# A change to a kernel

A Trainium2 kernel in raw Bass. Each change is traced through the code before it is run; then its result is given, and at the end why.

## The inputs

From the reference program:

~~~python
D_MODEL = 1024
BATCH = 1
SEQ = 512
DEPTH = 2
GRID_W = 64
CTX_LEN = 256
D_FF = 4 * D_MODEL
N_MOD = 6
MLA_HEADS = 8
QK_NOPE = 64
QK_ROPE = 32
QK_DIM = QK_NOPE + QK_ROPE
V_DIM = 64
MLA_WIDTH = MLA_HEADS * V_DIM
Q_LORA = 256
KV_LORA = 128
AXIS_DIM = QK_ROPE // 2
ROPE_THETA = 10000.0
Q_BLOCK = 128
SM_SCALE = 1.0 / math.sqrt(QK_DIM)
CONF_WIDTH = 256
CONF_K = 31
SC_WIDTH = 256
SC_K = 3
MIX_WIDTH = MLA_WIDTH + CONF_WIDTH + SC_WIDTH
Q_END = Q_LORA
KV_START = Q_END
KV_END = KV_START + KV_LORA
ROPE_END = KV_END + QK_ROPE
CONF_END = ROPE_END + 2 * CONF_WIDTH
IN_WIDTH = CONF_END + 3 * SC_WIDTH
EPS = 1e-6
DEPTH_2 = 1
HEAD_DIM = 64
ROPE_DIMS = HEAD_DIM // 4
ROPE_THETA_2 = 500000.0
NORM_EPS = 1e-6
NEG_INF = -1e30
NSA_HEADS = 8
NSA_KV_GROUPS = 2
NSA_Q_PER_KV = NSA_HEADS // NSA_KV_GROUPS
CMP_BLOCK = 32
CMP_STRIDE = 16
CMP_HIDDEN = 256
SLC_BLOCK = 64
SLC_TOPN = 16
FORCE_SCORE = 1e3
WIN = 512
NSA_QBLOCK = 64
DIL_PATTERNS = ((128, 1), (512, 4), (2048, 16))
def setup_inputs(seed=0):
    out = dict(first_inputs(seed))
    for name, value in second_inputs(seed + 1).items():
        if name != "x":
            out[name + "_2"] = value
    return out
def setup_inputs(seed=0):
    import zlib
    import numpy as np
    out = dict(_drawn_inputs(seed))
    spreads = {}
    factors = {'g_q': 4.124,
     'conf_dw_b': 3.534,
     'conf_ln_b': 4.733,
     'norm1_g_2': 4.546,
     'nsa_q_norm_2': 8.0,
     'nsa_k_norm_2': 8.0,
     'cmp_pe_k_2': 6.522,
     'dil_q_norm_2': 8.0,
     'dil_k_norm_2': 8.0,
     'cmp_pe_v_2': 6.922,
     'norm2_g_2': 8.0}
    for name, (base, spread) in spreads.items():
        noise = np.random.default_rng([zlib.crc32(name.encode()), seed]).standard_normal(out[name].shape)
        drawn = base * np.exp(spread * noise) if base else spread * noise
        out[name] = __import__('jax').numpy.asarray(drawn.astype(out[name].dtype))
    for name, factor in factors.items():
        out[name] = (out[name] * factor).astype(out[name].dtype)
    return out
~~~

## The kernel

This version passes the check below. Parts that the changes do not touch are left out, as marked.

~~~python
from contextlib import ExitStack
import numpy as np
import concourse.bass as bass
from concourse import mybir
ALU = mybir.AluOpType
ACT = mybir.ActivationFunctionType
AX = mybir.AxisListType
F32 = mybir.dt.float32
FR = mybir.dt.float32r
U32 = mybir.dt.uint32
EPS = 1e-6
NEG = -1e30
# ... lines 13 to 34 left out
PART_OF = {event: part for part, events in {
# ... lines 36 to 70 left out
class Signal:
    def __init__(self, sem, step):
        self.sem, self.step, self.value, self.at = sem, step, 0, {}
# ... lines 74 to 76 left out
class Engine:
    def __init__(self, k, e):
        self.k, self.e, self.seen, self.recent, self.split_to = k, e, {}, None, -1
    def wait_ge(self, name, key):
        if self.k.counting:
            return
        part = PART_OF.get(name, name)
        s = self.k.signals[part]
        value = s.at[name, key]
        if self.seen.get(part, 0) < value:
            self.seen[part] = value
            self.e.wait_ge(s.sem, value)
    def done(self, name, key, step=1):
        part = PART_OF.get(name, name)
        s = self.k.signals.get(part)
        if s is None:
            s = self.k.signals[part] = Signal(self.k.nc.alloc_semaphore(f"s_{part}"), step)
        s.value += step
        assert self.k.counting or s.at[name, key] == s.value, (name, key)
        s.at[name, key] = s.value
        if step == 1:
            self.recent = (name, key)
        return s.sem, step
    def landed(self, name, key=0):
        return self.done(name, key, 16)
# ... lines 102 to 107 left out
class Ring:
    def __init__(self, bufs):
        self.bufs, self.at = bufs, {}
# ... lines 111 to 113 left out
    def take(self, eng, key, *ends):
        i, before = self.free.pop(0)
        for end in before:
            eng.wait_ge(*end)
        self.at[key] = self.bufs[i]
        if ends:
            self.free.append((i, ends))
        else:
            self.held[key] = i
        return self.bufs[i]
    def give(self, key, *ends):
        self.free.append((self.held.pop(key), ends))
    def of(self, key):
        return self.at.get(key, self.bufs[0])
class Linear:
    def __init__(self, name, nslab, K, ncol, segs, hh, hl, ready, ends, side=1, order=None, lat=None, view=None):
        self.name, self.nslab, self.K, self.ncol, self.hh, self.hl = name, nslab, K, ncol, hh, hl
        self.segs = segs if callable(segs) else lambda c: segs
        self.ready, self.ends, self.side, self.order = ready, ends, side, order or list(range(K))
        self.lat, self.view = lat, view or (lambda buf, kk, z: buf[:, kk, z])
        self.per = ncol // 128
        self.n = nslab * self.per
        self.end = ("chunk", (name, self.n - 1))
    def groups(self):
        c = 0
        while c < self.n:
            g = list(range(c, c + (self.side if c == 0 else 1)))
# ... lines 141 to 146 left out
class Room:
    def __init__(self, nc, at):
        self.nc, self.at = nc, at
    def tensor(self, name, shape, dt=F32):
# ... lines 151 to 153 left out
        t = self.nc.alloc_sbuf_tensor_at(name, shape, dt, offset=self.at)
        self.at += (size + 31) // 32 * 32
        return t
def memory(k, nc, io):
    base = Room(nc, (nc.sbuf_base + 63) // 64 * 64)
    new = base.tensor
    k.X = new("X", [128, 8, 768])
    y_at = base.at
    k.Y = new("Y", [128, 8, 768])
    k.stage = [new(f"stage{i}", [128, SLAB]) for i in range(2)]
    at = base.at
    k.WH = [new(f"WH{i}", [128, SLAB], FR) for i in range(2)]
    k.WL = [new(f"WL{i}", [128, SLAB], FR) for i in range(2)]
    ta_at = base.at
    k.ta = [new(f"TA{i}", [128, 768]) for i in range(2)]
    k.WKV = nc.alloc_sbuf_tensor_at("WKV", [128, 1024], F32, offset=base.at)
# ... lines 170 to 173 left out
    k.ones = new("ones", [128, 128])
# ... lines 175 to 177 left out
    r = Room(nc, base.at)
    new = r.tensor
    k.cols = [new(f"cols{i}", [128, 165]) for i in range(2)]
    k.MODs = [new(f"MODs{i}", [128, 48, 2]) for i in range(2)]
    k.mrow = [new(f"mrow{i}", [128, 256]) for i in range(2)]
# ... lines 183 to 196 stand in the diff
    k.AHm = nc.alloc_sbuf_tensor_at("AHm", [128, 4, 768], FR, offset=r.at)
    k.ALm = nc.alloc_sbuf_tensor_at("ALm", [128, 4, 768], FR, offset=r.at + 12288)
    h = Room(nc, z.at)
    k.HH = h.tensor("HH", [128, 8, 768], FR)
    k.HL = h.tensor("HL", [128, 8, 768], FR)
# ... lines 202 to 212 stand in the diff
    k.MX = new("MX", [128, 2, 64])
    k.ACC = new("ACC", [128, UW - 32])
    k.fold = new("fold", [128, 64])
    s = Room(nc, base.at)
    new = s.tensor
    k.HH2 = new("HH2", [128, 8, 512], FR)
    k.HL2 = new("HL2", [128, 8, 512], FR)
    after_h2 = s.at
    k.cosN = new("cosN", [128, 512])
    k.sinN = new("sinN", [128, 512])
    k.rotN = new("rotN", [128, 128])
    k.bones = new("bones", [128, 128])
    k.ob = [new(f"OB{i}", [128, 512])[:, :] for i in range(2)] + [t[:, 0:512] for t in k.td]
    new = Room(nc, s.at).tensor
# ... lines 227 to 234 left out
    k.cosC = new("cosC", [128, 32])
    k.sinC = new("sinC", [128, 32])
# ... lines 237 to 255 left out
    new = Room(nc, s.at).tensor
# ... lines 257 to 262 left out
    new = Room(nc, s.at).tensor
# ... lines 264 to 268 left out
def peer_memory(k, nc, at, ta_at, y_at, yflat):
    def put(name, shape, offset, dt=F32):
        return nc.alloc_sbuf_tensor_at(name, shape, dt, offset=offset)
    hp_at, lp_at, g_at = at, at + 16384, at + 32768
# ... lines 273 to 278 left out
    new = Room(nc, ga_at + 6144).tensor
# ... lines 280 to 313 left out
    k.ub = [put(f"UB{i}", [128, 1024], o) for i, o in enumerate((y_at, lp_at + 12288, qp3_at, td_at))]
    new = Room(nc, late_at).tensor
# ... lines 316 to 448 left out
        for kk in range(8):
# ... lines 450 to 459 left out
        mm = pe.e.transpose(p[:, 512 + 128 * j:640 + 128 * j], k.mrow[mod_turn(l, s) % 2][:, 128 * j:128 * j + 128], k.ident[:, :])
# ... lines 461 to 470 left out
        before = (l, i - 2) if i >= 2 else (l - 1, i + 22)
# ... lines 472 to 478 left out
def vector_mod_close(k, dve, l, s):
# ... lines 480 to 482 left out
    dve.e.tensor_reduce(m, p[:, 512:768].rearrange("p (c g r) -> p c r g", c=2, g=4)[:, :, 0:2, :], AX.X,
                        ALU.add).then_inc(*dve.done("mod_sum", (l, s)))
    dve.wait_ge("mod_sum", (l, s))
    dve.e.tensor_tensor(
        m, m, k.cols[l][:, o:o + 2].rearrange("p (c v) -> p c v", v=1).broadcast_to([128, 2, 2]),
        ALU.add).then_inc(*dve.done("mod_set", (l, s)))
def vector_scales(k, dve, l, dst, m, g, plus):
    dve.wait_ge("mod_set", (l, 4 * m + 3))
    for v in range(2):
        dve.e.scalar_tensor_tensor(k.AB[:, dst, :, v], k.MODs[l][:, 8 * m:8 * m + 8, v], plus, k.cols[l][:, g:g + 8],
                                   ALU.add, ALU.mult).then_inc(*dve.done("scale", (l, dst, v)))
# ... lines 494 to 504 left out
        for part in parts:
# ... lines 506 to 570 left out
def vector_square_sum(k, dve, name, c, a, b):
    t, before = k.TA.of((name, c)), k.TA.of((name, c - 1))
# ... lines 573 to 575 left out
    dve.e.tensor_tensor(t[:, a:b], t[:, a:b], before[:, a:b], ALU.add).then_inc(*dve.done("sq_sum", (name, c)))
# ... lines 577 to 582 left out
        for (s0, sn) in segs:
# ... lines 584 to 591 left out
    for (s0, sn) in segs:
        mm = pe.e.matmul(p[:, s0:s0 + sn], k.ones[:, :], t[:, s0:s0 + sn], start=(c == 0), stop=(c == n - 1))
# ... lines 594 to 610 left out
def scalar_norm_split(k, act, name, n, segs, shift, hh, *free, between=None):
    for c in range(n):
        if between:
            between(k, act, c)
        for (s0, sn) in segs:
# ... lines 616 to 618 left out
            for end in free:
                act.wait_ge(*end)
# ... lines 621 to 625 left out
def vector_norm_split(k, dve, name, src, segs, scale, shift, hh, hl, *free, between=None):
    def low(c):
        t = k.TD.of((name, c))
        for (s0, sn) in segs:
# ... lines 630 to 632 left out
            for end in free:
                dve.wait_ge(*end)
# ... lines 635 to 645 left out
        for (s0, sn) in segs:
# ... lines 647 to 662 left out
        for (s0, sn) in segs:
# ... lines 664 to 669 left out
    for (s0, sn) in segs:
# ... lines 671 to 685 left out
        t, before = ring.of((kind, y, c)), ring.of((kind, y, c - 1))
# ... lines 687 to 706 left out
def tensor_moment(k, pe, y, l, c, segs):
# ... lines 708 to 710 left out
    for m, o in enumerate(MOMENTS if c > 5 else MOMENTS[0:2]):
# ... lines 712 to 714 left out
        for (s0, sn) in segs:
            v, n, z = which(s0), sn // 4, o + s0 // 4
            gain = [None, k.AB[:, 5, c, v:v + 1], k.AB[:, 3, 7, v:v + 1] if c == 7 else None][m]
            w = k.ones[:, 0:32] if gain is None else gain.broadcast_to([128, 32])
# ... lines 719 to 728 left out
        mm = pe.e.matmul(p[:, 256 * q:256 * q + n], k.ident[:, 32 * q:32 * q + 1].broadcast_to([128, 128]), t[:, o:o + n],
                         start=True, stop=True)
# ... lines 731 to 749 left out
        for (s0, sn) in segs:
# ... lines 751 to 754 left out
def vector_roots(k, dve, names, segs, slab, xx, ss):
# ... lines 756 to 767 left out
    dve.e.scalar_tensor_tensor(u, p[:, MOMENTS[2]:MOMENTS[2] + n], 2.0, u, ALU.mult, ALU.add).then_inc(*dve.done("gains", (y, 1)))
# ... lines 769 to 771 left out
    dve.e.tensor_tensor(ss[:, 0:n], u, xx[:, 0:n], ALU.add).then_inc(*dve.done("summed", y))
# ... lines 773 to 775 left out
def vector_add_norm_split(k, dve, names, slab, segs, gain, scale, shift, hh, hl, *free):
# ... lines 777 to 779 left out
    def low(c):
        u = k.TD.of((x, c))
        for (s0, sn) in segs:
            z = slice(s0, s0 + sn)
            dve.wait_ge("norm_hi", (x, c, s0))
            for end in free:
                dve.wait_ge(*end)
            i = dve.e.scalar_tensor_tensor(hl[:, c, z], u[:, z], shift(c, s0) if shift else 0.0, hh[:, c, z].bitcast(F32),
                                           ALU.add, ALU.subtract)
# ... lines 789 to 793 left out
        for (s0, sn) in segs:
# ... lines 795 to 798 left out
    def added(c):
        dve.wait_ge("norm_t", (y, c, segs[-1][0]))
        dve.e.tensor_tensor(k.X[:, c, a:b], k.X[:, c, a:b], k.TD.of((y, c))[:, a:b], ALU.add).then_inc(
# ... lines 802 to 808 left out
        for (s0, sn) in segs:
# ... lines 810 to 821 left out
def vector_norm_in_place(k, dve, name, src, segs, gain, key):
# ... lines 823 to 825 left out
    for c, s in enumerate(src):
# ... lines 827 to 831 left out
def pool_start(k, pool, io):
    pool.e.dma_start(k.ident[:, :], io["ident"]).then_inc(*pool.landed("ident"))
    pool.e.dma_start(k.ones[:, :], io["ones"]).then_inc(*pool.landed("ones"))
    for i in range(2):
# ... lines 836 to 842 stand in the diff
    dve.e.memset(k.epsc[:, :], EPS).then_inc(*dve.done("eps", 0))
    dve.e.memset(k.csil[:, :], 0.0).then_inc(*dve.done("csil_zeroed", 0))
    dve.wait_ge("eps", 0)
    for name in ("cols0", "cols1", "cols2", "cosM", "sinM", "x_lat", "x_ctx"):
        dve.wait_ge(name, 0)
    dve.wait_ge("ident", 0)
    dve.e.tensor_tensor(k.fold[:, :], k.ident[:, 0:64], k.ident[:, 64:128], ALU.add).then_inc(*dve.done("fold", 0))
# ... lines 850 to 855 left out
def vector_first_pair(k, dve, j):
# ... lines 857 to 860 left out
    for v in range(2):
        op = dve.e.scalar_tensor_tensor(k.AB[:, 0, z, v], k.MODs[0][:, 8 + 2 * j:10 + 2 * j, v], 1.0,
                                        k.cols[0][:, G_PRE + 2 * j:G_PRE + 2 * j + 2], ALU.add, ALU.mult)
# ... lines 864 to 895 left out
    for (s0, sn) in (LAT, CTX):
# ... lines 897 to 909 left out
def tensor_start(k, pe):
    name = ("x", 0)
    pe.wait_ge("ident", 0)
    pe.wait_ge("ones", 0)
    p = k.psum.take(pe, ("stat", name))
    for c in range(8):
        t = k.TD.of(("x_sq", c)) if c % 2 else k.TA.of((name, c))
        pe.wait_ge(*(("x_sq", c) if c % 2 else ("square", (name, c))))
        for (s0, sn) in (LAT, CTX):
            n, z = sn // 4, s0 // 4
            for q in range(4):
                mm = pe.e.matmul(p[32 * q:32 * q + 32, z:z + n], k.ones[:, 0:32], t[:, s0 + n * q:s0 + n * q + n],
# ... lines 922 to 931 left out
        mm = pe.e.matmul(p[:, 256 * q:256 * q + 192], k.ident[:, 32 * q:32 * q + 1].broadcast_to([128, 128]),
                         k.RS.of("xx")[:, 192:384], start=True, stop=True)
# ... lines 934 to 940 left out
    if kk in closed:
        tensor_mod_close(k, pe, 0, closed[kk])
    if kk in begun:
# ... lines 944 to 948 left out
def padded(buf, c, s0, sn):
    o = 16 if s0 == 0 else 16 + 512 + 16
    return buf[:, c, o:o + sn]
def z_event(l, kind):
    return "z_dve" if kind[0] in "ac" else "z_act", (l, kind)
# ... lines 954 to 957 left out
def tensor_z(k, pe, l):
    segs = both(l)
    for c in tensor_linear(k, pe, z_linear(k, l), None, None if l else tensor_first):
        if c == 6:
# ... lines 962 to 972 stand in the diff
    else:
        scalar_norm_split(k, act, ("x", 0), 8, [LAT, CTX], shift_of(k, 0, 0), k.HH, between=scalar_first)
    L = z_linear(k, l)
    for c in scalar_linear(k, act, L):
# ... lines 977 to 981 left out
            g = k.G2.take(act, (l, kind), ("z_dve", (l, Z_KINDS[c + 1])))
        act.wait_ge("chunk", (L.name, c))
# ... lines 984 to 990 stand in the diff
            i = act.e.activation(g[:, a:b], p[:, a:b], ACT.Sigmoid)
        elif kind[0] == "h":
# ... lines 993 to 995 left out
        i.then_inc(*act.done("z_act", (l, kind)))
# ... lines 997 to 999 left out
        if kind == "q1":
            act.wait_ge("z_act", (l, "q1"))
            scalar_square(k, act, ("kvn", l), 0, k.ZKV, 0, 768, k.ZS)
            for j in range(2):
                scalar_square(k, act, ("qn", l), j, k.ZQ[:, j, :], a, b, k.ZS)
        if kind == "g1":
            rows = [(("kvn", l), 128, [LAT, CTX], ("kv_normed", l)), (("qn", l), 256, both(l), ("q_normed", l))]
            for name, D, segs, end in rows:
                scalar_rstd_log(k, act, name, 1 if D == 128 else 2, D, segs, k.psum, end)
            for name, D, segs, end in rows:
                scalar_rstd_root(k, act, name, segs)
def vector_z(k, dve, l):
# ... lines 1012 to 1018 left out
    for i, t in enumerate((k.U, k.CH)):
# ... lines 1020 to 1025 left out
    for c in vector_linear(k, dve, L):
# ... lines 1027 to 1034 left out
        dve.wait_ge("z_act", (l, Z_KINDS[c - 1]))
        dve.wait_ge("zeroed", (l, 1))
        for (s0, sn) in L.segs(c):
            i = dve.e.tensor_tensor(padded(dst, j, s0, sn), p[:, s0:s0 + sn], g[:, s0:s0 + sn], ALU.mult)
        i.then_inc(*dve.done("z_dve", (l, kind)))
        if kind == "a1":
            col, segs = k.cols[l], both(l)
            vector_norm_in_place(k, dve, ("kvn", l), [k.ZKV[:, :]], [LAT, CTX], lambda c: col[:, G_KV + c:G_KV + c + 1],
# ... lines 1043 to 1049 stand in the diff
        units += [(h, 128 * qt, 0, 768) for qt in range(4)]
        if l == 0:
            units += [(h, 512 + 128 * qt, 512, 256) for qt in range(2)]
# ... lines 1053 to 1063 left out
def att_order(l):
    units, behind = att_units(l), att_behind(l)
    per = len(units) // 8
    scored, turned, outs, pairs, head, done = [], [], [], [], [], 0
    yield "head", (0, 0)
    for tt in range(4):
        yield "v", tt
    yield "head", (0, 1)
    yield "v", 4
    yield "v", 5
    yield "head", (0, 2)
    for n, u in enumerate(units + [None, None, None]):
# ... lines 1076 to 1079 left out
            if out % 2 == 1:
                pairs.append(out // 2)
        if u is not None:
# ... lines 1083 to 1089 stand in the diff
            yield "behind", behind.pop(0)
        if ended is not None:
            yield "pair", ended
        if len(scored) > 2 or (u is None and scored):
            yield "turn", scored[0]
            turned.append(scored.pop(0))
        if len(turned) > 1 or (u is None and turned):
            v = turned.pop(0)
# ... lines 1098 to 1117 left out
def att_last(l):
    return 640 if l == 0 else 384
def att_count(l):
    return 6 if l == 0 else 4
def tensor_att(k, pe, l):
# ... lines 1123 to 1125 left out
    for kind, u in att_order(l):
        if kind == "head":
            tensor_head(k, pe, l, *u)
        elif kind == "v":
# ... lines 1130 to 1147 stand in the diff
            pe.wait_ge("p_exp", (l, u))
            for b in range(u[3] // 128):
                mm = pe.e.transpose(p[:, 128 * b:128 * b + 128], pb[:, 128 * b:128 * b + 128], k.ident[:, :])
            mm.then_inc(*pe.done("turned", (l, u)))
        elif kind == "values":
            h, q0, k0, kn = u
            if q0 == 0:
# ... lines 1155 to 1158 left out
            for b in range(nb):
                for half in range(2):
                    t = nb * half + b
                    mm = pe.e.matmul(o[64 * half:64 * half + 64, q0:q0 + 128], k.V[:, k0 // 128 + t, 64 * h:64 * h + 64],
# ... lines 1163 to 1165 left out
            if q0 == att_last(l):
# ... lines 1167 to 1191 left out
        elif u[0] == "center":
            p = k.psum.take(pe, ("center", l), ("centered", (l, 1)))
            pe.wait_ge("conv", (l, 5))
            for (s0, sn) in segs:
                for j in range(2):
                    mm = pe.e.matmul(p[:, s0:s0 + sn], k.ones[:, :], k.Y[:, 4 + j, s0:s0 + sn], start=(j == 0), stop=(j == 1))
# ... lines 1198 to 1202 left out
            k.psum.give(("stat", (u[1], l)), ("rstd_ln", (u[1], l)))
    pe.mark(f"att{l}")
    tensor_stat(k, pe, ("att", l), 3, 4, segs)
# ... lines 1206 to 1216 stand in the diff
        pe.wait_ge("q_normed", l)
# ... lines 1218 to 1231 stand in the diff
    act.wait_ge(*z_linear(k, l).end)
    for kind, u in att_order(l):
        if kind == "v":
            act.wait_ge("v_mm", (l, u))
# ... lines 1236 to 1252 stand in the diff
            pb = k.Pb.take(act, (l, u), ("turned", (l, u)))
            act.wait_ge("row_max", (l, u))
            act.e.activation(pb[:, 0:u[3]], k.psum.of(("s", l, u))[:, 0:u[3]], ACT.Exp, bias=k.MX[:, 0, n:n + 1],
                             accum_out=k.MX[:, 1, n:n + 1]).then_inc(*act.done("p_exp", (l, u)))
        elif kind == "turn":
            ptb = k.PTb.take(act, (l, u), ("values", (l, u)))
            act.wait_ge("turned", (l, u))
# ... lines 1260 to 1282 left out
        elif u[0] == "root":
            end = ("conf_normed", (l, 1)) if u[1] == "conf" else ("branch", (l, int(u[1][2])))
            scalar_rstd(k, act, (u[1], l), 2, 256, segs, k.psum, end)
# ... lines 1286 to 1291 left out
def vector_att(k, dve, l):
# ... lines 1293 to 1297 left out
    dve.wait_ge(*z_linear(k, l).end)
    dve.wait_ge("z_act", (l, "b1"))
    if l == 0:
# ... lines 1301 to 1311 stand in the diff
            dve.e.tensor_reduce(k.MX[:, 0, m:m + 1], k.psum.of(("s", l, u))[:, 0:u[3]], AX.X, ALU.max,
                                negate=True).then_inc(*dve.done("row_max", (l, u)))
        elif kind == "out":
# ... lines 1315 to 1324 left out
        elif u[0] == "tap":
            _, i, j, t = u
            buf, taps, w0 = ((k.U, 31, CW), (k.CH, 3, SW))[i]
            src = buf[:, j, 16 + t - taps // 2:16 + t - taps // 2 + n]
            w = col[:, w0 + taps * j + t:w0 + taps * j + t + 1]
            if t == 0:
                if (i, j) != (0, 0):
                    dve.wait_ge("conv", (l, 3 + 2 * i + j))
                if i == 0:
                    op = dve.e.tensor_scalar(k.ACC[:, 0:n], src, w, col[:, DW_B + j:DW_B + j + 1], ALU.mult, ALU.add)
                else:
                    op = dve.e.tensor_scalar(k.ACC[:, 0:n], src, w, None, ALU.mult)
            else:
                dve.wait_ge("tap", (l, i, j, t - 1))
                op = dve.e.scalar_tensor_tensor(k.ACC[:, 0:n], src, w, k.ACC[:, 0:n], ALU.mult, ALU.add)
# ... lines 1340 to 1350 left out
        elif u[0] == "centered":
            dve.wait_ge("center", l)
            for j in range(2):
                dve.e.scalar_tensor_tensor(k.Y[:, 4 + j, a:b], k.psum.of(("center", l))[:, a:b], -1.0 / 256,
                                           k.Y[:, 4 + j, a:b], ALU.mult, ALU.add).then_inc(*dve.done("centered", (l, j)))
# ... lines 1356 to 1360 left out
                                           ALU.mult, ALU.mult).then_inc(*dve.done("conf_normed", (l, j)))
        elif u[0] == "branch":
            c0 = u[1]
# ... lines 1364 to 1378 stand in the diff
    pool.wait_ge(*z_linear(k, l).end)
    pool.wait_ge("norm_lo", (("x", l), 7))
    pool.e.dma_start(k.WQ[:, :, :], io["w_q_b"][l]).then_inc(*pool.landed(f"wq{l}"))
# ... lines 1382 to 1392 left out
def residual(l, part):
    return (("y", l), ("mlp", l)) if part == 0 else (("ymlp", l), ("x", l + 1))
def x_squares(k, l, part):
    return k.mrow[part] if l else k.ACC
# ... lines 1397 to 1418 left out
def scalar_mix(k, act, l):
# ... lines 1420 to 1423 left out
        for (s0, sn) in segs:
# ... lines 1425 to 1439 left out
    scalar_norm_split(k, act, ("mlp", l), 8, segs, shift_of(k, l, 3), k.HH, L.end)
    def high(g, c):
# ... lines 1442 to 1444 left out
        if g > 0:
            act.wait_ge(*down_linear(k, l, g - 1).end)
        act.e.activation(k.AHm[:, c, a:b], k.TA.of((("up", l, g), c))[:, a:b], ACT.Copy).then_inc(
            *act.done("act_hi", (l, g, c)))
    for g in range(8):
        U = up_linear(k, l, g)
# ... lines 1451 to 1475 left out
def vector_mix(k, dve, l):
# ... lines 1477 to 1483 left out
        for (s0, sn) in segs:
# ... lines 1485 to 1506 left out
    for g in range(8):
        U = up_linear(k, l, g)
        for c in vector_linear(k, dve, U):
# ... lines 1510 to 1515 left out
            if g > 0:
                dve.wait_ge(*down_linear(k, l, g - 1).end)
# ... lines 1518 to 1520 left out
        for c in vector_linear(k, dve, D):
            if g > 0:
                dve.wait_ge("chunk", (D.name, c))
                dve.wait_ge("down0" if g == 1 else "down", (l, g - 1, c))
                dve.e.tensor_tensor(k.Y[:, c, a:b], k.Y[:, c, a:b], k.psum.of((D.name, c))[:, a:b], ALU.add).then_inc(
# ... lines 1526 to 1550 left out
    if key[0] in ("ks", "kw"):
# ... lines 1552 to 1569 left out
    if key[0] in ("ks", "kw"):
        return [(0, 128, (k.KS if key[0] == "ks" else k.KW)[:, :])]
    return [(0, 128, head_rows(k, key))]
def tensor_rope(k, pe, key, step):
    n = 31 if key[0] == "kc" else 512
    if step == 2:
# ... lines 1576 to 1578 left out
        pe.e.matmul(p[:, 0:n], k.bones[:, :], t[:, 0:n], start=True, stop=True).then_inc(*pe.done("bones", key))
    elif step == 3:
        p = k.psn.take(pe, ("rot", key), ("rope_sin", key))
        pe.wait_ge("rope_scaled", key)
        pe.wait_ge("rotN", 0)
        pe.e.matmul(p[:, 0:n], k.rotN[:, :], head_rows(k, key), start=True, stop=True).then_inc(*pe.done("rot2", key))
def scalar_rope_raw(k, act, key, src):
    if key[0] not in ("q", "kc"):
# ... lines 1587 to 1593 left out
def scalar_rope_roots(k, act, keys):
    n = 31 if keys and keys[0][0] == "kc" else 512
    for key in keys:
        r, p = k.RS.take(act, key, ("rope_add", key)), k.psn.of(("bones", key))
        act.wait_ge("bones", key)
        act.e.activation(r[:, 0:n], p[:, 0:n], ACT.Ln, bias=k.epsc[:, 0:1], scale=1.0 / 64).then_inc(*act.done("rope_ln", key))
    for key in keys:
# ... lines 1601 to 1603 left out
def vector_rope2(k, dve, key, step):
    n = 31 if key[0] == "kc" else 512
    cos, sin = (k.cosC[:, 0:31], k.sinC[:, 0:31]) if key[0] == "kc" else (k.cosN[:, :], k.sinN[:, :])
    raw, r = head_rows(k, key), k.RS.of(key)
    if step == 2:
# ... lines 1609 to 1611 left out
        dve.e.scalar_tensor_tensor(raw, raw, head_gain(k, key), r[:, 0:n], ALU.mult, ALU.mult).then_inc(
            *dve.done("rope_scaled", key))
    elif step == 3:
        dve.wait_ge("rot2", key)
        dve.wait_ge("sinC" if key[0] == "kc" else "sinN", 0)
        dve.wait_ge("cosC" if key[0] == "kc" else "cosN", 0)
        dve.e.tensor_tensor(r[:, 0:n], k.psn.of(("rot", key))[:, 0:n], sin, ALU.mult).then_inc(*dve.done("rope_sin", key))
        dve.e.tensor_tensor(raw, raw, cos, ALU.mult).then_inc(*dve.done("rope_cos", key))
# ... lines 1620 to 1633 left out
        for kk in range(8):
# ... lines 1635 to 1648 left out
def pool_heads(k, pool, io):
    pool.wait_ge(*down_linear(k, 1, 7).end)
    pool.e.dma_start(k.cosN[:, :], io["cosN"]).then_inc(*pool.landed("cosN"))
    pool.e.dma_start(k.sinN[:, :], io["sinN"]).then_inc(*pool.landed("sinN"))
    pool.e.dma_start(k.rotN[:, :], io["rotN"]).then_inc(*pool.landed("rotN"))
    pool.e.dma_start(k.bones[:, :], io["bones"]).then_inc(*pool.landed("bones_in"))
    pool.e.dma_start(k.W1, io["cmp_w1"]).then_inc(*pool.landed("cmp_w1"))
    pool.e.dma_start(k.PEt[:, :], io["cmp_pe"]).then_inc(*pool.landed("cmp_pe"))
    pool.e.dma_start(k.cosC[:, :], io["cosC"]).then_inc(*pool.landed("cosC"))
    pool.e.dma_start(k.sinC[:, :], io["sinC"]).then_inc(*pool.landed("sinC"))
# ... lines 1659 to 1814 left out
def nsa_order():
    yield [("block_scores", 0)]
    units = [(qt, c, j) for qt in range(4) for c in range(4) for j in range(2)]
    scored, turned = [], []
# ... lines 1819 to 2010 left out
def vector_nsa(k, dve, piece):
    for kind, u in piece:
        if kind == "block_scores":
# ... lines 2014 to 2024 left out
            dve.e.tensor_tensor(pcv, p[:, 0:256].rearrange("p (h c) -> p h c", h=8)[:, :, 0:31], msk,
                                ALU.add).then_inc(*dve.done("bs_masked", u))
# ... lines 2027 to 2031 left out
            dve.e.tensor_reduce(cst[:, 1, :], pcv, AX.X, ALU.add).then_inc(*dve.done("bs_sum", u))
# ... lines 2033 to 2064 left out
def dil_order():
    scored, turned = [], []
# ... lines 2067 to 2125 left out
def pool_gates(k, pool, io):
# ... lines 2127 to 2129 left out
    for hp in range(2):
        for i in range(6):
            pool.wait_ge(*out_end(d_head(hp, i)))
        for name, i, buf in (("dq", 0, k.QD[hp]), ("dk", 1, k.KD[hp])):
            pool.e.dma_start(buf[:, 0, :], io["dqk"][hp, i, 0]).then_inc(*pool.landed(f"{name}{hp}", 0))
# ... lines 2135 to 2257 left out
def vector_merge(k, dve):
# ... lines 2259 to 2274 left out
    for c in vector_linear(k, dve, nsa_up_linear(k)):
# ... lines 2276 to 2278 left out
        dve.e.scalar_tensor_tensor(gb[:, :], gb[:, :], 1.0, k.psn.of(("up_nsa", c))[:, 0:512], ALU.add, ALU.mult).then_inc(
# ... lines 2280 to 2282 left out
        dve.e.tensor_tensor(k.UP[:, c, :], k.UP[:, c, :], gb[:, :], ALU.add).then_inc(*dve.done("upm", c))
# ... lines 2284 to 2286 left out
    for c in vector_linear(k, dve, o2_linear(k)):
        dve.wait_ge("chunk", ("w_o2", c))
        dve.e.tensor_tensor(k.X[:, c, 0:512], k.X[:, c, 0:512], k.psn.of(("w_o2", c))[:, 0:512], ALU.add).then_inc(
# ... lines 2290 to 2316 left out
def scalar_queries(k, act):
    scalar_rstd(k, act, ("p", 0), 8, 1024, [LAT], k.psn, norm_end(("p", 0), 8, [LAT]))
    for c in range(8):
        act.wait_ge("norm_t", (("p", 0), c, 0))
        act.wait_ge(*o2_linear(k).end)
# ... lines 2322 to 2331 left out
def vector_queries(k, dve):
    def low(c):
        dve.wait_ge("norm_hi", (("p", 0), c, 0))
        dve.wait_ge(*o2_linear(k).end)
        dve.e.scalar_tensor_tensor(
            k.LP[:, :, c, :], k.TD.of((("p", 0), c))[:, 0:512].rearrange("p (b t) -> p b t", b=4), 0.0,
            k.HP[:, :, c, :].bitcast(F32), ALU.add, ALU.subtract).then_inc(*dve.done("norm_lo", (("p", 0), c)))
# ... lines 2339 to 2352 left out
def dealt(n, i):
    at, out = 0.0, []
# ... lines 2355 to 2461 left out
def vector_route(k, dve, pieces):
    for kind, tt, i in pieces:
# ... lines 2464 to 2479 left out
        elif kind == "choose" and 9 <= i <= 16:
            h = i - 9
            if h == 0:
                m1 = k.M1[:, :, :].rearrange("p (h c) k -> p h c k", c=2)
                at = 0
# ... lines 2485 to 2494 left out
        elif kind == "choose" and i == 17:
# ... lines 2496 to 2514 left out
            dve.e.scalar_tensor_tensor(m16, m16, 15.0, m40, ALU.add, ALU.add).then_inc(*dve.done("mask2", tt))
            dve.wait_ge("mask2", tt)
            dve.e.tensor_tensor(k.AB2[:, 0, :], m16, m56, ALU.add).then_inc(*dve.done("mask", tt))
# ... lines 2518 to 2522 left out
            dve.e.tensor_reduce(k.sg[:, 0, :], gv, AX.X, ALU.add).then_inc(*dve.done("g_sum", tt))
# ... lines 2524 to 2539 left out
        elif kind == "choose" and i in (19, 21):
# ... lines 2541 to 2548 left out
            dve.e.tensor_reduce(k.EE[:, c, :], k.CAND[:, :, :, :].rearrange("p h a b -> p (h a) b"), AX.X,
                                ALU.add).then_inc(*dve.done("picked", (tt, c)))
        elif kind == "choose" and i == 22 and tt == SPARSE:
            dve.wait_ge("picked", (tt, 1))
            dve.e.scalar_tensor_tensor(k.ET[:, :], k.EE[:, 0, :], 128.0, k.EE[:, 1, :], ALU.mult, ALU.add).then_inc(
# ... lines 2554 to 2649 left out
def scalar_weigh(k, act, g, c):
    act.wait_ge("w_mul", (g, c))
    if g >= 2:
        act.wait_ge(*p_linear(k, g - 2).end)
# ... lines 2654 to 2659 left out
def vector_weigh_low(k, dve, g, c):
    dve.wait_ge("w_hi", (g, c))
    if g >= 2:
        dve.wait_ge(*p_linear(k, g - 2).end)
# ... lines 2664 to 2716 left out
def vector_rows_out(k, dve, slot):
# ... lines 2718 to 2720 left out
    if slot == step_slot(STEPS - 1) + 2 * BACK + 2:
        dve.wait_ge("rows_back", 0)
        x = k.X[:, :, NDENSE:512]
        dve.e.tensor_tensor(x, x, k.psw.of("back")[:, :].rearrange("p (c t) -> p c t", c=8), ALU.add).then_inc(
# ... lines 2725 to 2740 left out
def vector_late(k, dve):
    for g in range(32):
        L = p_linear(k, g)
        for c in vector_linear(k, dve, L):
            if g > 0:
                dve.wait_ge("chunk", (L.name, c))
                dve.wait_ge("pd0" if g == 1 else "pd", (g - 1, c))
                dve.e.tensor_tensor(k.Y2[:, c, :], k.Y2[:, c, :], k.psn.of((L.name, c))[:, 0:NDENSE], ALU.add).then_inc(
                    *dve.done("pd", (g, c)))
            if g == 31:
                dve.wait_ge("pd", (g, c))
                dve.e.tensor_tensor(k.X[:, c, 0:NDENSE], k.X[:, c, 0:NDENSE], k.Y2[:, c, :], ALU.add).then_inc(
# ... lines 2753 to 2863 left out
def rings(k):
# ... lines 2865 to 2868 left out
    k.psum = ring(k.ps)
    k.psw, k.psn = ring(k.ps[0:2]), ring([p[:, z:z + 512] for p in k.ps[2:4] for z in (0, 512)])
    k.TA, k.TD, k.RS = ring(k.ta), ring(k.td), ring(k.rs)
    k.G2, k.KRr, k.QR = ring(k.g2), ring(k.kr), ring(k.qr)
# ... lines 2873 to 2899 left out
def slabs(w, kc, ncol):
    k, n = w.shape
    w = w.reshape(k // (128 * kc), kc, 128, n // ncol, ncol)
    return np.ascontiguousarray(w.transpose(0, 3, 2, 1, 4)).reshape(k // (128 * kc), n // ncol, 128, kc * ncol)
def columns(v):
    return np.ascontiguousarray(np.asarray(v).reshape(-1, 128).T)
def tables():
    f = np.float32
    t = np.arange(512)
# ... lines 2909 to 2921 stand in the diff
        c, s = np.ones((128, len(pos)), f), np.zeros((128, len(pos)), f)
        for o in (0, 8, 64, 72):
            c[o:o + 8], s[o:o + 8] = np.cos(a).T, np.sin(a).T
        return c, s
    cosN, sinN = rope2(t)
    end = np.arange(31) * 16 + 31
    cc, ss = rope2(end)
    cosC, sinC = np.ones((128, 32), f), np.zeros((128, 32), f)
    cosC[:, 0:31], sinC[:, 0:31] = cc, ss
    rotN = np.zeros((128, 128), f)
    for o in (0, 64):
        for i in range(8):
            rotN[o + 8 + i, o + i] = -1
            rotN[o + i, o + 8 + i] = 1
    bones = np.zeros((128, 128), f)
    bones[:64, :64] = 1
    bones[64:, 64:] = 1
    valid = end[None, :] <= t[:, None]
    cmask = np.zeros((128, 2, 4, 32), f)
    cmask[:, 0, :, 0:31] = np.where(valid, 0, NEG).reshape(4, 128, 31).transpose(1, 0, 2)
    cmask[:, 1, :, 0:31] = valid.reshape(4, 128, 31).transpose(1, 0, 2)
    p = np.arange(128)
    slide = np.where(np.arange(896)[None, :] <= p[:, None] + 384, 0, NEG).astype(f)
    dmask = np.zeros((128, 4, 768), f)
    for a in range(4):
# ... lines 2947 to 2949 left out
        d = p[:, None] - p[None, :]
        dmask[:, a, 512:640] = np.where(d >= 0, 0, NEG)
# ... lines 2952 to 2958 stand in the diff
    f = np.float32
    d = dict(tables())
    rows3 = lambda x: np.ascontiguousarray(x.T.reshape(8, 128, -1).transpose(1, 0, 2))
    d["xT"] = rows3(a["x"][0])
    d["ctxT"] = rows3(a["ctx"][0])
    d["cT"] = np.ascontiguousarray(np.stack([a["c"][0].reshape(8, 128).T, a["c_ctx"].reshape(8, 128).T], -1))
    cols = []
    for l in range(2):
        cw = a["conf_dw_w"][l].reshape(31, 2, 128).transpose(2, 1, 0).reshape(128, 62)
        sw = a["sc_dw_w"][l].reshape(3, 2, 128).transpose(2, 1, 0).reshape(128, 6)
        cols.append(np.concatenate([columns(a[n][l]) for n in ("g_pre_mix", "g_post_mix", "g_pre_mlp", "g_post_mlp", "g_q", "g_kv",
                                                              "conf_dw_b", "conf_ln_g", "conf_ln_b", "g_branch")]
                                   + [cw, sw, columns(a["b_mod"][l])], 1))
    d["cols"] = np.ascontiguousarray(np.stack(cols))
# ... lines 2973 to 2976 left out
    c2 = np.concatenate(c2, 1)
    d["cols2"] = np.ascontiguousarray(np.concatenate([c2, np.zeros((128, 32 - c2.shape[1]), f)], 1))
# ... lines 2979 to 2993 stand in the diff
    for c in range(4):
        order += half(64 * c) + half(64 * (c + 4))
    order += ch(768) + ch(1024)
    order += ch(896) + ch(1152)
    D0 = 1304
    dil = lambda g, kind, hp: ch(D0 + 768 * g + 256 * kind + 128 * hp)
    heads = slabs(w[:, order], 8, 256)[0]
    d["win2"] = heads
    d["gate2"] = slabs(np.concatenate([w[:, 1280:1304], np.zeros((1024, 104), f)], 1), 8, 128)[0, 0]
# ... lines 3003 to 3010 left out
    for j in range(16):
        o += ch(3608 + 128 * j)
# ... lines 3013 to 3020 left out
    d["cmp_w1"] = np.concatenate([a["cmp_w1_k_2"].reshape(32, 64, 256).transpose(1, 0, 2),
                                  a["cmp_w1_v_2"].reshape(32, 64, 256).transpose(1, 0, 2)], 0)
    w2 = [a[n].reshape(2, 128, 64).transpose(1, 0, 2) for n in ("cmp_w2_k_2", "cmp_w2_v_2")]
    d["cmp_w2"] = np.ascontiguousarray(np.stack([np.concatenate([x, x], -1) for x in w2], 1))
    d["cmp_pe"] = np.ascontiguousarray(np.concatenate([a["cmp_pe_k_2"].T, a["cmp_pe_v_2"].T], 0))
    sk = np.zeros((128, 256), f)
    sk[0:64, 0:128], sk[64:128, 128:256] = a["peer_subkeys_2"][0].T, a["peer_subkeys_2"][1].T
    d["subk"] = sk
    d["u2"] = slabs(np.ascontiguousarray(a["peer_u_2"].T), 8, 256)[0]
    d["v2"] = slabs(a["peer_v_2"], 4, 512).reshape(64, 128, 2048)
    d["u_rows"], d["v_rows"] = a["peer_u_2"], a["peer_v_2"]
    return {k: np.ascontiguousarray(v) for k, v in d.items()}
def program(nc, arrays):
    io = {n: nc.dram_tensor(f"in_{n}", v.shape, F32, kind="ExternalInput").ap() for n, v in arrays.items()}
# ... lines 3035 to 3041 left out
def kernel(**inputs):
# ... lines 3043 to 3049 left out
    return np.ascontiguousarray(o.transpose(1, 0, 2).reshape(1024, 512).T).reshape(1, 512, 1024)
~~~

## The check

Each version is built for the chip and then run in the instruction-level simulator with its race detector on. The run must end, and the outputs must be finite and agree with the reference within bounds. A version can fail by a data race, a semaphore race, a deadlock, NaN or inf, wrong values, a read of memory that it has not written, or a refusal by the build. The simulator fills memory that was never written with NaN and refuses most reads of bytes that still belong to an earlier tile.

## Change 1, to the kernel above

~~~diff
--- before.py
+++ after.py
@@ -183,14 +183,13 @@
     k.csil = new("csil", [128, 48])
     k.AB = new("AB", [128, 6, 8, 2])
     k.cT = new("cT", [128, 8, 2])
-    k.rotM = new("rotM", [96, 96])
-    k.cosM = new("cosM", [96, 512])
-    k.sinM = new("sinM", [96, 512])
+    k.cosM = new("cosM", [128, 512])
+    k.sinM = new("sinM", [128, 512])
     z = Room(nc, r.at)
     new = z.tensor
     k.ZQ = new("ZQ", [128, 2, 768])
     k.ZKV = new("ZKV", [128, 768])
-    k.KR = new("KR", [96, 768])
+    k.KR = new("KR", [128, 768])
     k.U = new("U", [128, 2, UW])
     k.CH = new("CH", [128, 2, UW])
     k.g2 = [new(f"G2{i}", [128, 768]) for i in range(2)]
@@ -202,11 +201,12 @@
     homes = [at + 8192, at + 24576] + [y_at + 8192 * i for i in range(3)] + [r.at + 8192 * i for i in range(3)]
     k.first = [nc.alloc_sbuf_tensor_at(f"first{n}", [128, SLAB], F32, offset=o) for n, o in enumerate(homes)]
     new = Room(nc, z.at).tensor
-    k.WQ = new("WQ", [128, 2, 768])
+    k.WQ = new("WQ", [128, 2, 1024])
     k.tda = [new(f"TDa{i}", [96, 512]) for i in range(2)]
     k.V = new("V", [128, 6, 512])
-    k.qr = [new(f"QR{i}", [96, 768]) for i in range(2)]
-    k.kr = [new(f"KRr{i}", [96, 768]) for i in range(2)]
+    k.qr = [new(f"QR{i}", [128, 768]) for i in range(2)]
+    k.kr = [[nc.alloc_sbuf_tensor_at(f"KRr{l}{i}", [96, 768], F32, offset=at + 8192 * l + 3072 * i) for l in range(2)]
+            for i in range(2)] + [[new("KRr2", [96, 768])] * 2]
     k.pb = [new("Pb", [128, 768])] + k.g2
     k.ptb = [new(f"PTb{i}", [128, 768]) for i in range(2)]
     k.ot = [new(f"OT{i}", [128, 768]) for i in range(2)]
@@ -836,7 +836,6 @@
         pool.e.dma_start(k.cols[i][:, :], io["cols"][i]).then_inc(*pool.landed(f"cols{i}"))
     pool.e.dma_start(k.cols2[:, :], io["cols2"]).then_inc(*pool.landed("cols2"))
     pool.e.dma_start(k.cT[:, :, :], io["cT"]).then_inc(*pool.landed("cT"))
-    pool.e.dma_start(k.rotM[:, :], io["rotM"]).then_inc(*pool.landed("rotM"))
     pool.e.dma_start(k.cosM[:, :], io["cosM"]).then_inc(*pool.landed("cosM"))
     pool.e.dma_start(k.sinM[:, :], io["sinM"]).then_inc(*pool.landed("sinM"))
 def vector_start(k, dve):
@@ -962,11 +961,6 @@
             tensor_stat(k, pe, ("kvn", l), 0, 1, [LAT, CTX], None, k.ZS)
             for j in range(2):
                 tensor_stat(k, pe, ("qn", l), j, 2, segs, None, k.ZS)
-        if c == 7:
-            p = k.psum.take(pe, ("krot", l), ("rope_s", (l, "k")))
-            pe.wait_ge("z_act", (l, "kr"))
-            pe.wait_ge("rotM", 0)
-            pe.e.matmul(p[0:96, 0:512], k.rotM[:, :], k.KR[:, 0:512], start=True, stop=True).then_inc(*pe.done("rot", (l, "k")))
 def scalar_z(k, act, l):
     if l == 1:
         act.wait_end("layer0", "pe")
@@ -984,7 +978,7 @@
         if kind == "kv":
             i = act.e.activation(k.ZKV[:, a:b], p[:, a:b], ACT.Copy)
         elif kind == "kr":
-            i = act.e.activation(k.KR[:, a:b], p[0:96, a:b], ACT.Copy)
+            i = act.e.activation(k.KR[:, a:b], p[:, a:b], ACT.Copy)
         elif kind[0] == "q":
             i = act.e.activation(k.ZQ[:, int(kind[1]), a:b], p[:, a:b], ACT.Copy)
         elif kind[0] == "g":
@@ -1043,7 +1037,7 @@
                                  ("kv_normed", l))
             vector_norm_in_place(k, dve, ("qn", l), [k.ZQ[:, j, :] for j in range(2)], segs,
                                  lambda c: col[:, G_Q + c:G_Q + c + 1], ("q_normed", l))
-            vector_rope(k, dve, k.KR, ("krot", l), (l, "k"))
+            vector_rope(k, dve, k.KR, ("z_act", (l, "kr")), (l, "k"))
 def att_units(l):
     units = []
     for h in range(8):
@@ -1083,7 +1077,7 @@
             yield "scores", u
             scored.append(u)
             if n % per == per - 4 and u[0] + 1 < 8:
-                head = [(u[0] + 1, part) for part in range(3)]
+                head = [(u[0] + 1, part) for part in range(u[0] % 2 == 0, 3)]
         if head:
             yield "head", head.pop(0)
         if behind:
@@ -1130,18 +1124,16 @@
             p = k.psum.take(pe, ("v", l, u), ("v", (l, u)))
             pe.wait_ge("kv_normed", l)
             pe.wait_ge(f"wkv{l}", 0)
-            pe.e.matmul(p[:, 0:512], k.ZKV[:, 128 * u:128 * u + 128],
-                        k.WKV[:, :].rearrange("p (h a d) -> p h a d", h=8, a=2)[:, :, 1, :],
-                        start=True, stop=True).then_inc(*pe.done("v_mm", (l, u)))
+            pe.e.matmul(p[:, 0:512], k.ZKV[:, 128 * u:128 * u + 128], k.WKV[:, 512:1024], start=True, stop=True).then_inc(*pe.done("v_mm", (l, u)))
         elif kind == "scores":
             h, q0, k0, kn = u
             p = k.psum.take(pe, ("s", l, u), ("p_exp", (l, u)))
-            qb, kb = k.QR.of((l, h)), k.KRr.of((l, h))
+            qb, kb = k.QR.of((l, h)), k.KRr.of((l, h))[l]
             pe.wait_ge("k_head", (l, h))
             pe.wait_ge("kr_copy", l)
             pe.wait_ge("roped", (l, h))
             for (s0, sn) in ([LAT, CTX] if kn == 768 else [(0, 256)]):
-                mm = pe.e.matmul(p[:, s0:s0 + sn], qb[:, q0:q0 + 128], kb[:, k0 + s0:k0 + s0 + sn], start=True, stop=True)
+                mm = pe.e.matmul(p[:, s0:s0 + sn], qb[0:96, q0:q0 + 128], kb[:, k0 + s0:k0 + s0 + sn], start=True, stop=True)
             mm.then_inc(*pe.done("scores", (l, u)))
         elif kind == "turn":
             p, pb = k.psum.take(pe, ("t", l, u), ("p_turned", (l, u))), k.Pb.of((l, u))
@@ -1206,11 +1198,11 @@
 def tensor_head(k, pe, l, h, part):
     segs = both(l)
     if part == 0:
-        p = k.psum.take(pe, ("kh", l, h), ("k_head", (l, h)))
+        p = k.psum.take(pe, ("kh", l, h), ("k_head", (l, h + 1)))
         pe.wait_ge("kv_normed", l)
         pe.wait_ge(f"wkv{l}", 0)
         for (s0, sn) in (LAT, CTX):
-            mm = pe.e.matmul(p[:, s0:s0 + sn], k.WKV[:, 128 * h:128 * h + 128], k.ZKV[:, s0:s0 + sn], start=True, stop=True)
+            mm = pe.e.matmul(p[:, s0:s0 + sn], k.WKV[:, 64 * h:64 * h + 128], k.ZKV[:, s0:s0 + sn], start=True, stop=True)
         mm.then_inc(*pe.done("k_mm", (l, h)))
     elif part == 1:
         p = k.psum.take(pe, ("qh", l, h), ("q_head", (l, h)))
@@ -1218,14 +1210,9 @@
         pe.wait_ge(f"wq{l}", 0)
         for (s0, sn) in segs:
             for kk in range(2):
-                mm = pe.e.matmul(p[0:96, s0:s0 + sn], k.WQ[:, kk, 96 * h:96 * h + 96], k.ZQ[:, kk, s0:s0 + sn],
+                mm = pe.e.matmul(p[:, s0:s0 + sn], k.WQ[:, kk, 128 * h:128 * h + 128], k.ZQ[:, kk, s0:s0 + sn],
                                  start=(kk == 0), stop=(kk == 1))
         mm.then_inc(*pe.done("q_mm", (l, h)))
-    else:
-        p = k.psum.take(pe, ("rot", l, h), ("rope_s", (l, h)))
-        pe.wait_ge("q_head", (l, h))
-        pe.e.matmul(p[0:96, 0:512], k.rotM[:, :], k.QR.of((l, h))[:, 0:512], start=True,
-                    stop=True).then_inc(*pe.done("rot", (l, h)))
 def scalar_att(k, act, l):
     segs = both(l)
     a, b = span(segs)
@@ -1236,17 +1223,17 @@
             act.e.activation(k.V[:, u, :], k.psum.of(("v", l, u))[:, 0:512], ACT.Copy).then_inc(*act.done("v", (l, u)))
         elif kind == "head":
             h, part = u
-            end = ("scores", (l, (h, att_last(l)) + ((512, 256) if l == 0 else (0, 768))))
+            end = lambda h: ("scores", (l, (h, att_last(l)) + ((512, 256) if l == 0 else (0, 768))))
             if part == 0:
-                kb = k.KRr.take(act, (l, h), end)
-                act.wait_ge("kr_copy", l)
-                act.wait_ge("k_mm", (l, h))
-                act.e.activation(kb[0:64, :], k.psum.of(("kh", l, h))[0:64, 0:768],
-                                 ACT.Copy).then_inc(*act.done("k_head", (l, h)))
+                for j in range(2):
+                    kb = k.KRr.take(act, (l, h + j), end(h + j))[l]
+                    act.wait_ge("k_mm", (l, h))
+                    act.e.activation(kb[0:64, :], k.psum.of(("kh", l, h))[64 * j:64 * j + 64, 0:768],
+                                     ACT.Copy).then_inc(*act.done("k_head", (l, h + j)))
             elif part == 1:
-                qb = k.QR.take(act, (l, h), end)
+                qb = k.QR.take(act, (l, h), end(h))
                 act.wait_ge("q_mm", (l, h))
-                act.e.activation(qb[:, a:b], k.psum.of(("qh", l, h))[0:96, a:b], ACT.Copy,
+                act.e.activation(qb[:, a:b], k.psum.of(("qh", l, h))[:, a:b], ACT.Copy,
                                  scale=SM).then_inc(*act.done("q_head", (l, h)))
         elif kind == "scores":
             n = att_count(l) * u[0] + u[1] // 128
@@ -1301,11 +1288,11 @@
         vector_mod_close(k, dve, 0, 21)
     dve.wait_ge("roped", (l, "k"))
     for buf in k.kr:
-        i = dve.e.tensor_copy(buf[64:96, :], k.KR[64:96, :])
+        i = dve.e.tensor_copy(buf[l][64:96, :], k.KR[64:96, :])
     i.then_inc(*dve.done("kr_copy", l))
     for kind, u in att_order(l):
         if kind == "head" and u[1] == 2:
-            vector_rope(k, dve, k.QR.of((l, u[0])), ("rot", l, u[0]), (l, u[0]))
+            vector_rope(k, dve, k.QR.of((l, u[0])), ("q_head", (l, u[0])), (l, u[0]))
         elif kind == "scores":
             m = att_count(l) * u[0] + u[1] // 128
             dve.wait_ge("scores", (l, u))
@@ -1364,15 +1351,15 @@
             vector_norm_in_place(k, dve, (f"br{c0}", l), [k.Y[:, c0 + j, :] for j in range(2)], segs, gain(G_BR + c0),
                                  ("branch", (l, c0)))
     dve.mark(f"att{l}")
-def vector_rope(k, dve, buf, place, key):
+def vector_rope(k, dve, buf, raw, key):
     t = (k.TD if key[1] == "k" else k.TDa).take(dve, ("rope", key), ("roped", key))
-    dve.wait_ge("rot", key)
-    dve.e.tensor_tensor(t[0:96, 0:512], k.psum.of(place)[0:96, 0:512], k.sinM[:, :], ALU.mult).then_inc(
-        *dve.done("rope_s", key))
-    dve.e.tensor_tensor(buf[:, 0:512], buf[:, 0:512], k.cosM[:, :], ALU.mult).then_inc(*dve.done("rope_c", key))
+    t, rope, turned = t[64:96, 0:512], buf[64:96, 0:512], buf[96:128, 0:512]
+    dve.wait_ge(*raw)
+    dve.e.tensor_tensor(t, turned, k.sinM[96:128, :], ALU.mult).then_inc(*dve.done("rope_s", key))
+    dve.e.tensor_tensor(rope, rope, k.cosM[64:96, :], ALU.mult).then_inc(*dve.done("rope_c", key))
     dve.wait_ge("rope_s", key)
     dve.wait_ge("rope_c", key)
-    dve.e.tensor_tensor(buf[:, 0:512], buf[:, 0:512], t[0:96, 0:512], ALU.add).then_inc(*dve.done("roped", key))
+    dve.e.tensor_tensor(rope, rope, t, ALU.add).then_inc(*dve.done("roped", key))
 def pool_att(k, pool, io, l):
     pool.wait_ge("roped", (l, "k"))
     pool.e.dma_start(k.WKV[:, :], io["w_kv_b"][l]).then_inc(*pool.landed(f"wkv{l}"))
@@ -2909,13 +2896,10 @@
     inv = (f(1.0) / (f(10000.0) ** (np.arange(0, 16, 2, dtype=f) / f(16)))).astype(f)
     ar, ac = (t // 64).astype(f)[:, None] * inv, (t % 64).astype(f)[:, None] * inv
     ang = np.concatenate([ar, ar, ac, ac], -1).astype(f)
-    cosM, sinM = np.ones((96, 512), f), np.zeros((96, 512), f)
-    cosM[64:], sinM[64:] = np.cos(ang).T, np.sin(ang).T
-    rotM = np.zeros((96, 96), f)
-    for o in (64, 80):
-        for i in range(8):
-            rotM[o + 8 + i, o + i] = -1
-            rotM[o + i, o + 8 + i] = 1
+    cosM, sinM = np.zeros((128, 512), f), np.zeros((128, 512), f)
+    cosM[64:96], sinM[96:128] = np.cos(ang).T, np.sin(ang).T
+    for o in (96, 112):
+        sinM[o:o + 8] *= -1
     inv2 = (f(500000.0) ** (-(np.arange(8, dtype=f) * f(2.0) / f(16)))).astype(f)
     def rope2(pos):
         a = (pos.astype(f)[:, None] * inv2[None, :]).astype(f)
@@ -2952,7 +2936,7 @@
         dmask[:, a, 640:768] = np.where((d >= 0) & (d % 4 == 0), 0, NEG)
     begins = [0, 16, 24, 32, 40, 44, 48, 52, 56, 58, 60, 62, 64, 66, 68, 70]
     iota = np.tile(np.concatenate([np.arange(128), begins]).astype(f), (128, 1))
-    return dict(cosM=cosM, sinM=sinM, rotM=rotM, cosN=cosN, sinN=sinN, cosC=cosC, sinC=sinC, rotN=rotN, bones=bones,
+    return dict(cosM=cosM, sinM=sinM, cosN=cosN, sinN=sinN, cosC=cosC, sinC=sinC, rotN=rotN, bones=bones,
                 cmask=cmask, slide=slide, dmask=dmask, iota=iota, ident=np.eye(128, dtype=f), ones=np.ones((128, 128), f))
 def lay_out(a):
     a = {k: np.asarray(v) for k, v in a.items()}
@@ -2979,15 +2963,17 @@
     d["w_mod"] = np.stack([slabs(a["w_mod"][l], 8, 256)[0] for l in range(2)])
     w = a["w_in"]
     ch = lambda s: list(range(s, s + 128))
-    order = (ch(256) + list(range(320, 416)) + list(range(320, 352)) + ch(0) + ch(128)
+    turned = [o + (i + 8) % 16 for o in (0, 16) for i in range(16)]
+    order = (ch(256) + list(range(320, 416)) + [384 + i for i in turned] + ch(0) + ch(128)
              + ch(672) + ch(416) + ch(800) + ch(544)
              + ch(1440) + ch(1184) + ch(1568) + ch(1312) + ch(928) + ch(1056))
     d["w_in"] = np.stack([slabs(w[l][:, order], 8, 256)[0] for l in range(2)])
     d["w_o"] = np.stack([slabs(a["w_o"][l], 8, 256)[0] for l in range(2)])
     d["w1"] = np.stack([slabs(a["w_mlp_in"][l], 8, 256)[0] for l in range(2)])
     d["w2"] = np.stack([slabs(a["w_mlp_out"][l], 4, 512).reshape(16, 128, 2048) for l in range(2)])
-    d["w_q_b"] = np.ascontiguousarray(a["w_q_b"].reshape(2, 2, 128, 768).transpose(0, 2, 1, 3))
-    d["w_kv_b"] = a["w_kv_b"]
+    heads = [96 * h + i for h in range(8) for i in list(range(96)) + [64 + i for i in turned]]
+    d["w_q_b"] = a["w_q_b"][:, :, heads].reshape(2, 2, 128, 1024).transpose(0, 2, 1, 3)
+    d["w_kv_b"] = a["w_kv_b"].reshape(2, 128, 8, 2, 64).transpose(0, 1, 3, 2, 4).reshape(2, 128, 1024)
     w = a["w_in_2"]
     half = lambda s: list(range(s, s + 64))
     order = half(512) + half(640) + half(576) + half(704)
~~~

### Trace

**Step 1, the hunks in order.**
- `memory`: `rotM` goes, and `cosM`, `sinM` and `KR` become 128 partitions.
- `WQ` grows to 1024 columns. `qr` becomes 128 rows. `k.kr` becomes three pairs indexed by layer, two of them placed at `at + 8192 * l + 3072 * i`.
- `pool_start`: the `rotM` load goes. `tensor_z`: the `krot` PSUM take and its matmul go.
- `scalar_z`: `kr` evacuates 128 rows. `vector_z`: rope waits on `z_act`.
- `att_order`: part 0 is listed only for even heads.
- `tensor_att`: V reads `WKV[:, 512:1024]`, and scores read `qb[0:96]` and `[l]`.
- `tensor_head`: part 0 serves two heads, q is 128 wide, part 2 is empty.
- `scalar_att`: two `k_head` writes, and the wait on `kr_copy` goes.
- `vector_att` and `vector_rope`: rope without PE. Host tables and weight orders follow.

**Step 2, space.** `rotM` frees 384 bytes per partition. `cosM`, `sinM`, `KR` and `qr` keep their bytes per partition. `WQ` adds 2048 and `kr` drops one 3072-byte buffer, so nothing grows.

**Step 3, what lies under the placed `kr`.** `at` is where `WH[0]` starts. One slab is [128, 2048] fp32, 8192 bytes. Layer 0 takes `at` to `at + 6144`, inside WH0; layer 1 takes the same span of WH1. Is that slab live in attention? `w_in` has 14 chunks of 128 columns, so 7 slabs. If slots alternate from 0, z of layer 0 ends on slab 6, slot 0. Then w_o has 4 slabs, up 16 and down 16, which is 36. Layer 1's z is slabs 43 to 49, ending in slot 1. The `[l]` index therefore names the slot of z's last slab. A w_o slab 0 split ahead goes to the other slot. Slab w_o 1 wants the `kr` slot. If ACT splits it in `scalar_mix`, ACT has already waited `turned` for all units, so every `scores` is done. The split code is left out, so this rests on the slot alternation.

**Step 4, writes into that slot.** Both `vector_att` and `scalar_att` open with `wait_ge(*z_linear(k, l).end)`, the last reader of the slab. ACT writes rows 0 to 63 and DVE rows 64 to 95, which are disjoint. So does the removed ACT wait on `kr_copy` matter? PE still has `pe.wait_ge("kr_copy", l)` and `pe.wait_ge("k_head", (l, h))` before the matmul. A later ACT overwrite of rows 64 to 95 learns of the copy through `turned`. Nothing is lost.

**Step 5, KRr2.** Its offset from `z.at` is 8192 + 4096 + 12288 + 6144 = 30720, within HL (24576 to 49152). PE's last reads of HL end with z, and PE read HL only after DVE wrote it, so the z end covers both. The third entry is `[t] * 2`, so `buf[l]` is valid, and all three get rope rows each layer.

**Step 6, the KRr ring by hand.** Part 0 of head 0 takes slot 0 (head 0) and slot 1 (head 1). Head 2's part 0 arrives during head 1's units: head 2 takes slot 2, head 3 takes slot 0 waiting on the end of head 0's scores. Part 0 of head 4: slot 1 waits head 1, slot 2 waits head 2. Part 0 of head 6: slot 0 waits head 3, slot 1 waits head 4, while head 5 is running. Each awaited score is earlier in PE's program. Layer 1 begins at slot 2, last used by head 5 of layer 0. No cycle forms.

**Step 7, schedule of heads.** `range(u[0] % 2 == 0, 3)` takes a bool, which Python accepts as an index. `u[0]` = 0 gives parts 1, 2 for head 1; `u[0]` = 1 gives 0, 1, 2 for head 2; `u[0]` = 6 gives 1, 2 for head 7. In layer 0 `per` is 6 and the parts fall at n%6 = 2, 3, 4; in layer 1 at n%4 = 0, 1, 2. All come before the next head's scores.

**Step 8, PSUM release.** `kh` is freed by `("k_head", (l, h + 1))`, the second ACT read, and h+1 ≤ 7. Both dones are made in order by ACT. The removed takes `krot` and `rot` vanish with their release events `rope_s` and with the waits on `rot`. No printed wait on `rot` or `rotM` remains.

**Step 9, operand rules.** `k_head` for j = 1 reads PSUM partitions 64 to 127 and writes SBUF 0 to 63. It has a single input and both starts lie on quadrants. In rope, `turned` and `sinM[96:128]` both start at 96, with output at 64. The next op has both inputs at 64, and the add has `rope` and `t` both at 64. The Trainium skill's VectorE page warns about two SBUF inputs in different quadrants; here they always match. `TDa` has 96 rows and the slice 64 to 95 fits.

**Step 10, rope ordering.** The q rope waits `q_head`, the k rope waits `z_act` for `kr`. The final add waits `rope_s` and `rope_c`, so in-place use is ordered. ACT reuses a QR slot after the older head's `scores`, which PE issued only after `roped`, so DVE's read of rows 96 to 127 is covered. The WKV load still waits `roped` of "k", so if WKV lies over TD (those lines are left out) the temporary is finished.

**Step 11, values of rope.** Old `rotM` gave out[i] = -x[i+8] and out[i+8] = x[i] in each 16. `turned` gives row i = x[i+8] and row i+8 = x[i]; `sinM` is negated at 96 to 103 and 112 to 119. The signs agree. `KV_END` is 384, so `384 + i` names the rope columns and 320 to 415 puts them in rows 64 to 95. For q, `64 + i` in each 96-wide head is right, and scale SM reaches both copies. Columns 512 to 767 remain unroped, as before.

**Step 12, weights.** 8 × 128 = 1024 columns match `WQ`. `w_kv_b` becomes (kind, head, d): K in 0 to 511, V in 512 to 1023, heads in order. `64 * h` to `64 * h + 128` with even h holds heads h and h+1, landing in rows 0 to 63 and 64 to 127. V keeps head-major order, as `64 * h` in the values matmul expects.

**Step 13, fresh reads.** `KR[96:128]` is written by ACT from a full 128-column chunk; QR rows 96 to 127 by `q_head`. Every row read has a writer.

**Step 14, weighing.** No fault was found on the printed lines. The riskiest new access is `kr` inside WH. It is closed at the front by the wait on `z_linear(k, l).end`, and at the back by the slot parity and ACT's waits on `turned`. If the hidden split ran ahead by more than one slab, a race would follow. The parity matching both layers makes that unlikely, so the forecast is a pass.

Verdict before the run: it passes the check (chance of passing: 80 in 100).

### Result

The version passed the check. It also gave the right result on a Trainium2 chip.

## Why change 1 passed

A near version failed with a data race:

~~~text
RaceCondition: Single-core race (core 0)
WRITE(HL_90) without proper synchronization with prior op WRITE(ACC_117) which is DVE instruction #291, but this WRITE is only synchronized with DVE instructions through #290.
Prior Instruction I-24682 : DVE TensorCopy wait:S[s_normed]>=29 out=[dt.float32@ACC_117_set:[[784, 128], [1, 192]]] in=[dt.float32@TD1_61_set+256:[[768, 128], [1, 192]]]  update:S[s_normed]++1
Current Instruction I-24696 : DVE TensorTensor wait:S[s_mix_evicted]>=17 out=[dt.float32r@HL_90_set+5376:[[6144, 128], [1, 512]]] in=[dt.float32@Y_50_set+5376:[[6144, 128], [1, 512]], dt.float32@HH_89_set+5376:[[6144, 128], [1, 512]]] op=AluOpType.subtract 
~~~

From that version to this one:

~~~diff
--- before.py
+++ after.py
@@ -206,6 +206,6 @@
     k.V = new("V", [128, 6, 512])
     k.qr = [new(f"QR{i}", [128, 768]) for i in range(2)]
-    k.kr = [[nc.alloc_sbuf_tensor_at(f"KRr{l}{i}", [96, 768], F32, offset=at + 8192 * l + o) for l in range(2)]
-            for i, o in enumerate((0, 3072, 16384))]
+    k.kr = [[nc.alloc_sbuf_tensor_at(f"KRr{l}{i}", [96, 768], F32, offset=at + 8192 * l + 3072 * i) for l in range(2)]
+            for i in range(2)] + [[new("KRr2", [96, 768])] * 2]
     k.pb = [new("Pb", [128, 768])] + k.g2
     k.ptb = [new(f"PTb{i}", [128, 768]) for i in range(2)]
~~~

The weak place is the layout behind the key buffers. `WQ` gains 2048 bytes per partition and `kr` keeps one 3072-byte buffer in this room instead of two, so everything after them moves down 1024 bytes relative to `z.at`.

Counted from `z.at`, `HL` covers 24576 to 49152. With `[[new("KRr2", [96, 768])] * 2]`, `OT` ends at 49152, `MX` adds 512, and `ACC` starts at 49664, so it clears `HL` by 512 bytes. Before the change it started at 50688.

The near version placed the third key buffer at `at + 8192 * l + 16384`, in the `WL` buffers, and took nothing from this room. `ACC` then began at 46592 and ran 3136 bytes to 49728, over the tail of `HL`.

The message names that pair. The DVE copy writes 192 columns of `ACC`, bytes 46592 to 47360. The DVE subtract writes `HL` from element 5376, bytes 46080 to 48128. In layer 0 `x_squares` also returns `k.ACC`, so `ACC` can be used outside the taps; the copy's source line is left out.

The subtract was synchronized only through DVE instruction #290, and the copy is #291. The deciding rule is the message's: overlapping writes need synchronization, even when both are on DVE. Here the addresses are disjoint, so none is needed.

The trace in hindsight. The forecast was right, but the trace missed the closest risk. Step 2 stopped at "so nothing grows" and never placed the buffers behind `kr`; the distance from `ACC` to the end of `HL` fell from 1536 to 512 bytes. Step 5 came nearest, with 30720 for `KRr2` and 24576 to 49152 for `HL`, both correct, but did not go on to `ACC`.

Step 3 rested on a guess about slot alternation and on the left-out split code; the pass supports its conclusion that the `WH` placement is safe, without showing the alternation itself. Steps 3 to 6 cover the key buffers' own bytes and ring.

To carry over. When a change grows, drops or moves a buffer in a room laid over another one, recompute the offsets of every buffer behind it, and check that one still used after the phase stays clear of the tensors that come alive there.
